# A change to a kernel

A Trainium2 kernel in raw Bass. Each change is traced through the code before it is run; then its result is given, and at the end why.

## The inputs

From the reference program:

~~~python
D_MODEL = 1024
BATCH = 1
SEQ = 512
DEPTH = 2
N_EVEN = (DEPTH + 1) // 2
N_ODD = DEPTH // 2
EPS = 1e-6
GDN_HEADS = D_MODEL // 256
GDN_DK = 128
GDN_DV = 128
GDN_CONV = 4
GDN_CHUNK = 64
SB_HEADS = D_MODEL // 128
SB_DH = 64
SB_BLOCK = 128
RET_HEADS = D_MODEL // 256
RET_DK = 256
RET_DV = 512
RET_CHUNK = 128
ROPE_BASE = 10000.0
FFN_HIDDEN = ((8 * D_MODEL // 3 + 255) // 256) * 256
GDN_QK = GDN_HEADS * GDN_DK
GDN_VW = GDN_HEADS * GDN_DV
SB_W = SB_HEADS * SB_DH
HYB_SPLITS = (GDN_QK, GDN_QK, GDN_VW, GDN_VW, GDN_HEADS, GDN_HEADS, SB_W, SB_W, SB_W)
HYB_IN = sum(HYB_SPLITS)
CONV_CH = 2 * GDN_QK + GDN_VW
MIX_W = GDN_VW + SB_W
RET_QK = RET_HEADS * RET_DK
RET_VW = RET_HEADS * RET_DV
RET_SPLITS = (RET_QK, RET_QK, RET_VW, RET_VW)
RET_IN = sum(RET_SPLITS)
HEAD_DIM = 64
MOBA_HEADS = 8
MOBA_BLOCK = 256
MOBA_TOPK = 3
MOBA_QCHUNK = 16
DIFF_HEADS = 4
DIFF_HEAD_DIM = 64
DIL_HEADS = 8
DIL_CONFIGS = ((128, 1), (512, 4), (2048, 16))
DIL_BLOCK = 128
def setup_inputs(seed=0):
    out = dict(first_inputs(seed))
    for name, value in second_inputs(seed + 1).items():
        if name != "x":
            out[name + "_2"] = value
    return out
def setup_inputs(seed=0):
    import zlib
    import numpy as np
    out = dict(_drawn_inputs(seed))
    spreads = {}
    factors = {'sb_q_norm': 5.977,
     'sb_k_norm': 6.518,
     'even_norm1_2': 3.061,
     'diff_subln_2': 4.568,
     'odd_norm1_2': 8.0,
     'mla_q_norm_2': 8.0,
     'mla_kv_norm_2': 8.0,
     'ffn_norm_2': 2.99,
     'ffn_conv_b_2': 4.285}
    for name, (base, spread) in spreads.items():
        noise = np.random.default_rng([zlib.crc32(name.encode()), seed]).standard_normal(out[name].shape)
        drawn = base * np.exp(spread * noise) if base else spread * noise
        out[name] = __import__('jax').numpy.asarray(drawn.astype(out[name].dtype))
    for name, factor in factors.items():
        out[name] = (out[name] * factor).astype(out[name].dtype)
    return out
~~~

## The kernel

This version passes the check below. Parts that the changes do not touch are left out, as marked.

~~~python
from contextlib import ExitStack
import numpy as np
import concourse.bass as bass
from concourse import mybir
F32 = mybir.dt.float32
F32R = mybir.dt.float32r
ALU = mybir.AluOpType
ACT = mybir.ActivationFunctionType
P = 128
T = 512
NEG = -1.0e30
ADD, SUB, MUL, MAX, MIN = ALU.add, ALU.subtract, ALU.mult, ALU.max, ALU.min
# ... lines 13 to 22 left out
MOD = {"nm0": 0, "nf0": 24, "nm1": 48, "nf1": 72}
GATE = {"hyb": 16, "s0": 40, "ret": 64, "s1": 88, "even": None, "c0": None, "odd": None, "c1": None}
NEXT = {"s1": "en", "even": "fn0", "c0": "on", "odd": "fn1"}
STAGES = ["hyb", "s0", "ret", "s1", "even", "c0", "odd", "c1"]
SHARED = {name: sem for sem, names in {
    "pe_delta": "l2_sum gate_turned token_gate_sum decay by_token products level half halfT pw new po kv go_sum",
    "act_delta": "l2_sq l2_rs_ln l2_rs token_gate_act dec_exp decayed kbg y nw vn go_sq go_t go_rs_ln go_rs silu pre_out",
    "dve_delta": "conv l2 gate_rows ab token_gate beta kb qd dec vb kdec lt at mask0 triT tri state go",
# ... lines 31 to 36 left out
    "pool_latent": "lq_lo lk_lo",
    "act_heads": "pexp pt_act lam_exp o_sqr o_rs_ln o_rs",
    "dve_heads": "smax nmax rden weights pt_dve lam_mul lam_sum lam rden_lam sub qk",
    "pe_heads": "score turned pv o_sq bias_mm",
    "act_retention": "pv_sq rs_o_ln rs_o g",
# ... lines 42 to 48 stand in the diff
        return lambda *args, **kw: self
class Line:
    def __init__(self, who, e, events, sems):
        self.who, self.e, self.events, self.sems = who, e, events, sems
        self.n, self.passed, self.table = {}, {}, None
    def up(self, signal, *event, by=1):
        sem = SHARED.get(signal, signal)
        self.n[sem] = self.n.get(sem, 0) + by
        if self.sems is None:
            assert self.events.setdefault(signal, (self.who, {}))[0] == self.who, signal
            assert event not in self.events[signal][1], (signal, event)
            self.events[signal][1][event] = self.n[sem]
            return None, by
        return self.sems[sem], by
    def also(self, signal, *event):
        if self.sems is None:
            self.events[signal][1][event] = self.n[SHARED.get(signal, signal)]
    def dma(self, signal, *event):
        return self.up(signal, *event, by=16)
    def wait_ge(self, signal, *event):
        if self.sems is None:
            return
        sem, count = SHARED.get(signal, signal), self.events[signal][1][event]
        if self.passed.get(sem, 0) < count:
            self.passed[sem] = count
            self.e.wait_ge(self.sems[sem], count)
class Memory:
# ... lines 76 to 82 left out
        self.raw = [sb(f"raw{i}", 2048) for i in range(3)]
        self.whi = [sb(f"whi{i}", 2048, F32R) for i in range(2)]
        self.wlo = [sb(f"wlo{i}", 2048, F32R) for i in range(2)]
# ... lines 86 to 94 left out
        self.mod = sb("mod", 96)
        self.acol = sb("acol", 16)
        self.csil = sb("csil", 8)
        self.sacc = sb("sacc", T)
        self.rs = sb("rs", T)
        self.tmp = [sb(f"tmp{i}", T)[:, :] for i in range(2)]
        self.ada = [sb(f"ada{i}", 256)[:, :] for i in range(2)]
        self.FN = 11040
        self.F = sb("F", self.FN)
        self.ps = [ctx.enter_context(nc.psum_tensor(f"ps{i}", [P, T], F32)) for i in range(8)]
        self.plan = slab_order()
        self.at = {(name, j): n for n, (name, j, _) in enumerate(self.plan)}
        n = len(HYBRID_SLABS) + 2
        self.slot = [i % 2 if i < n else (2, n % 2, (n + 1) % 2)[(i - n) % 3] for i in range(len(self.plan))]
# ... lines 109 to 112 left out
    def col(self, name, i=0, n=1):
        return self.cols[:, COLS[name] + i:COLS[name] + i + n]
    def xc(self, n):
        return self.x[:, n * T:(n + 1) * T]
    def h(self, k):
        return self.hh[:, k * T:(k + 1) * T], self.hl[:, k * T:(k + 1) * T]
# ... lines 119 to 122 left out
    def f(self, at, n=T):
        assert at + n <= self.FN
        return self.F[:, at:at + n]
    def w(self, n):
        name, j, size = self.plan[n]
        kc = KC.get(name[:-1] if name[-2:] in ("t0", "t1") else name, 8)
        cut = lambda a: a[n % 2][:, 0:size].rearrange("p (k n) -> p k n", k=kc)
        return cut(self.whi), cut(self.wlo)
KC = {"mluq": 2, "mlukv": 1, **{f"{t}{l}out": 11 for t in ("fs", "fc") for l in range(2)}}
def sp_slab(e, s, m, n):
# ... lines 133 to 136 left out
    if m.slot_before[n] is not None:
        s.wait_ge("wlo", m.slot_before[n])
    elif i == 2:
        s.wait_ge("o_lo", "hyb", 3)
    e.dma_start(m.raw[i][:, 0:size], m.dram[name][j]).then_inc(*s.dma(f"raw{i}", n))
def act_slab(e, s, m, n):
    if n >= len(m.plan):
        return
    size = m.plan[n][2]
    s.wait_ge(f"raw{m.slot[n]}", n)
    if n >= 2:
        s.wait_ge("tile", n - 2, "all")
    e.activation(m.whi[n % 2][:, 0:size], m.raw[m.slot[n]][:, 0:size], ACT.Copy).then_inc(*s.up("whi", n))
def dve_slab(e, s, m, n):
    if n >= len(m.plan):
        return
    size = m.plan[n][2]
    s.wait_ge(f"raw{m.slot[n]}", n)
    if n >= 2:
        s.wait_ge("tile", n - 2, "all")
    s.wait_ge("whi", n)
    e.tensor_tensor(m.wlo[n % 2][:, 0:size], m.raw[m.slot[n]][:, 0:size], m.whi[n % 2][:, 0:size].bitcast(F32), SUB).then_inc(*s.up("wlo", n))
def mm(e, out, l, r, start=True, stop=True):
    return e.matmul(out, l, r, start=start, stop=stop, skip_group_check=True)
def mm3(e, out, lh, ll, rh, rl, start, stop):
    mm(e, out, lh, rh, start, False)
    mm(e, out, ll, rh, False, False)
    return mm(e, out, lh, rl, False, stop)
# ... lines 165 to 168 left out
def pe_tiles(e, s, m, n, banks, src, ready):
    s.wait_ge("wlo", n)
    hi, lo = m.w(n)
    kc = hi.shape[1]
    for k in range(kc):
        ready(k)
        for c, b in enumerate(banks):
            t = mm3(e, m.ps[b][:, :], hi[:, k, c * P:(c + 1) * P], lo[:, k, c * P:(c + 1) * P], *src(k), k == 0, k == kc - 1)
# ... lines 177 to 180 left out
    s.also("tile", n, "all")
def table(e, s, func):
    if func in (ACT.Exp, ACT.Ln) and s.table != "natural_log_exp_and_others":
        s.table = "natural_log_exp_and_others"
        e.preload_act_table_set(s.table)
    elif func in (ACT.Silu, ACT.Gelu, ACT.Sigmoid):
        s.table = str(func)
    return func
# ... lines 189 to 194 stand in the diff
        s.wait_ge(f"x_in{n}", n)
    else:
        s.wait_ge("x", st, n)
    if n == 0:
        e.activation(m.sacc[:, :], x, ACT.Square).then_inc(*s.up("sq", st, n))
    else:
# ... lines 201 to 208 stand in the diff
        if n > 1:
# ... lines 210 to 220 stand in the diff
    s.wait_ge("sq", st, 6)
    mm(e, m.ps[bank][:, :], m.k("ones"), m.tmp[1], False, False)
    s.wait_ge("sq", st, 7)
    mm(e, m.ps[bank][:, :], m.k("ones"), m.tmp[0], False, True).then_inc(*s.up("squares", st))
def pe_squares_by_token(e, s, m, st, bank):
    for c in range(4):
        for n, part in enumerate((m.sacc[:, :], m.tmp[1], m.tmp[0])):
            t = mm(e, m.ps[bank][:, c:c + 1], part[:, c * P:(c + 1) * P], m.k("ones")[:, 0:1], n == 0, n == 2)
    t.then_inc(*s.up("squares_tok", st))
def act_rsqrt(e, s, m, out, ps, scale, signal, *event):
    e.activation(out, ps, table(e, s, ACT.Ln), scale=scale, bias=m.eps[:, 0:1]).then_inc(*s.up(signal + "_ln", *event))
    s.wait_ge(signal + "_ln", *event)
    e.activation(out, out, table(e, s, ACT.Exp), scale=-0.5).then_inc(*s.up(signal, *event))
def act_rs(e, s, m, st, bank):
    s.wait_ge("squares", st)
    act_rsqrt(e, s, m, m.rs[:, :], m.ps[bank][:, :], 1.0 / 1024, "rs", st)
# ... lines 237 to 255 stand in the diff
                    s.wait_ge("h_lo_pool", gain, n - 4)
            e.scalar_tensor_tensor(out=slot(n), in0=m.xc(n), scalar=m.acol[:, n:n + 1], in1=m.rs[:, :], op0=MUL, op1=MUL).then_inc(*s.up("normed", gain, n))
        if n and (n - 1) % 2 == 0:
# ... lines 259 to 270 stand in the diff
            e.activation(a, a, ACT.Identity, bias=b).then_inc(*s.up("h_sum", gain, n))
def pool_norm(e, s, m, gain):
    for n in range(1, 8, 2):
        a, (hi, lo) = m.f(m.FN - T * (n % 4 + 1)), m.h(n)
        s.wait_ge("h_sum", gain, n)
        e.tensor_tensor(lo, a, hi.bitcast(F32), SUB).then_inc(*s.up("h_lo_pool", gain, n))
def h_ready(s, gain):
    def ready(k):
        s.wait_ge("h_lo_pool" if gain in MOD and k % 2 else "h_lo", gain, k)
    return ready
def dve_ada(e, s, m, w, acc, key):
    w = w.rearrange("p (k n) -> p k n", k=8)
    a = m.ada[acc][:, 0:w.shape[2]]
    for k in range(8):
        if k:
            s.wait_ge("ada_k", *key, k - 1)
            e.scalar_tensor_tensor(out=a, in0=w[:, k, :], scalar=m.csil[:, k:k + 1], in1=a, op0=MUL, op1=ADD).then_inc(*s.up("ada_k", *key, k))
        else:
            s.wait_ge("csil")
            e.tensor_scalar(a, w[:, 0, :], m.csil[:, 0:1], None, MUL).then_inc(*s.up("ada_k", *key, 0))
        if k == 3:
            yield
def pe_ada(e, s, m, acc, n, bank, key, done="ada_k"):
    s.wait_ge(done, *key, 7)
    for c in range(n):
        t = mm(e, m.ps[bank][:, c:c + 1], m.ada[acc][:, c * P:(c + 1) * P], m.k("ones")[:, 0:1])
    t.then_inc(*s.up("ada_sum", *key))
def dve_ada_bias(e, s, m, col, n, bank, signal, key):
    s.wait_ge(signal, *key)
    e.tensor_tensor(m.mod[:, col:col + n], m.ps[bank][:, 0:n], m.col("adab", col, n), ADD).then_inc(*s.up("mod", *key))
# ... lines 301 to 310 left out
def sp_start(e, s, m):
    for n in range(4, 8):
        e.dma_start(m.xc(n), m.dram["x"][n]).then_inc(*s.dma(f"x_in{n}", n))
    for j in FIRST:
        if j == 3:
            sp_slab(e, s, m, 0)
        e.dma_start(first_slab(m, j), m.dram["ada0"][j]).then_inc(*s.dma(f"first{j}"))
    sp_slab(e, s, m, 1)
def act_start(e, s, m):
    e.dma_start(m.cols[:, :], m.dram["cols"]).then_inc(*s.dma("cols"))
    for n in range(4):
        e.dma_start(m.xc(n), m.dram["x"][n]).then_inc(*s.dma(f"x_in{n}", n))
    s.wait_ge("cols")
    s.wait_ge("eps")
    e.activation(m.csil[:, :], m.col("c", 0, 8), table(e, s, ACT.Silu)).then_inc(*s.up("csil"))
# ... lines 326 to 337 left out
def act_row(e, s, m, i):
# ... lines 339 to 341 left out
    e.activation(first_row(m, i), m.ps[1 + i % 2][0:1, 0:256], ACT.Copy).then_inc(*s.up("mod_row", i))
def act_start_norm(e, s, m, i):
    for n in (2 * i, 2 * i + 1):
        a, hi, b = m.f(m.FN - T * (n % 4 + 1)), m.h(n)[0], m.mod[:, n:n + 1]
        s.wait_ge("normed", "nm0", n)
        e.activation(hi, a, ACT.Identity, bias=b).then_inc(*s.up("h_hi", "nm0", n))
# ... lines 348 to 350 left out
def dve_start(e, s, m):
    s.wait_ge("cols")
    for what in ("scale 0", "scale 1", "norm 0", "scale 2", "norm 1", "norm 2", "slab 0", "scale 3", "norm 3"):
# ... lines 354 to 357 left out
        elif what == "scale":
            s.wait_ge(f"first{4 + i}")
            if i >= 2:
                s.wait_ge("ada_sum", "first", i - 2)
# ... lines 362 to 364 left out
def dve_start_norm(e, s, m, i):
    slot = lambda n: m.f(m.FN - T * (n % 4 + 1))
    at, a = 2 * i, m.acol[:, 2 * i:2 * i + 2]
    dve_ada_bias(e, s, m, 8 + at, 2, 3 + i % 2, "ada_sum", ("first", i))
    s.wait_ge("mod_turn", i)
    e.tensor_tensor(m.mod[:, at:at + 2], m.ps[5 + i % 2][:, 0:2], m.col("adab", at, 2), ADD).then_inc(*s.up("mod", "shift", i))
    s.wait_ge("mod", "first", i)
    e.scalar_tensor_tensor(out=a, in0=m.mod[:, 8 + at:10 + at], scalar=1.0, in1=m.col("nm0", at, 2), op0=ADD, op1=MUL).then_inc(*s.up("acol", "nm0", i))
    s.wait_ge("acol", "nm0", i)
    s.wait_ge("mod", "shift", i)
    s.wait_ge("rs", None)
    for n in (at, at + 1):
        s.wait_ge(f"x_in{n}", n)
        if i >= 2:
            s.wait_ge("h_hi", "nm0", n - 4)
            if n % 2:
                s.wait_ge("h_lo_pool", "nm0", n - 4)
        e.scalar_tensor_tensor(out=slot(n), in0=m.xc(n), scalar=m.acol[:, n:n + 1], in1=m.rs[:, :], op0=MUL, op1=MUL).then_inc(*s.up("normed", "nm0", n))
    s.wait_ge("h_hi", "nm0", at)
    hi, lo = m.h(at)
    e.scalar_tensor_tensor(out=lo, in0=slot(at), scalar=m.mod[:, at:at + 1], in1=hi.bitcast(F32), op0=ADD, op1=SUB).then_inc(*s.up("h_lo", "nm0", at))
# ... lines 386 to 392 left out
def pe_start(e, s, m):
    s.wait_ge("const")
    s.wait_ge("csil")
    for what in ("shift 0", "squares 0", "shift 1", "scale 0", "turn 0", "shift 2", "scale 1", "turn 1", "scale 2", "turn 2",
# ... lines 397 to 401 left out
        elif what == "shift":
            s.wait_ge(f"first{i}")
# ... lines 404 to 413 left out
def pe_start_scale(e, s, m, i):
    if i >= 2:
        s.wait_ge("mod", "first", i - 2)
    pe_ada(e, s, m, i % 2, 2, 3 + i % 2, ("first", i))
def pe_start_turn(e, s, m, i):
    if i >= 2:
        s.wait_ge("mod", "shift", i - 2)
# ... lines 421 to 428 left out
            pe_start_turn(e, s, m, 3)
        ready(k)
    return first_ready
FFN = {"s0": ("fs0", 0, False), "s1": ("fs1", 1, False), "c0": ("fc0", 0, True), "c1": ("fc1", 1, True)}
# ... lines 433 to 439 stand in the diff
        s.wait_ge("mod", *MOD_GATE[st])
    x, ps = m.xc(n), m.ps[bank][:, :]
    if gate is None:
        e.tensor_tensor(x, ps, x, ADD).then_inc(*s.up("x", *event))
    else:
# ... lines 445 to 450 stand in the diff
            u = 11 * half + j
            n = m.at[name + "in", u]
            pe_ffn_ada(e, s, m, st, n)
            if u >= 2:
# ... lines 455 to 460 stand in the diff
            if st == "s1" and u in (4,):
                pe_toeplitz(e, s, m)
        def act_ready(k):
            s.wait_ge("gated_lo", st, 11 * half + k)
        for n in range(8):
            slab = m.at[f"{name}out{half}", n]
            pe_ffn_ada(e, s, m, st, slab)
            if n == 0 and half == 0:
                if conv:
                    s.wait_ge("rs", "even" if st == "c0" else "odd")
                if st == "s1":
# ... lines 472 to 476 left out
            run(pe_tiles(e, s, m, slab, (4 + n % 3,), m.o, act_ready))
def act_ffn(e, s, m, st):
    name, l, conv = FFN[st]
    for half in range(2):
# ... lines 481 to 487 stand in the diff
                act_ffn_unit(e, s, m, st, u - 1)
            if j == 10:
                act_ffn_unit(e, s, m, st, u)
        for n in range(8):
            act_slab(e, s, m, m.at[f"{name}out{half}", n] + 1)
# ... lines 493 to 495 left out
def act_ffn_unit(e, s, m, st, u):
    name, l, conv = FFN[st]
    n, j, b = m.at[name + "in", u], u % 11, 2 * (u % 2)
    a = m.f(T1 + T * (u % 2))
    if conv:
        s.wait_ge("conv", st, u)
        if u >= 2:
# ... lines 503 to 512 stand in the diff
    e.activation(m.o(j)[0], m.f(T2 + T * (u % 2)), ACT.Copy).then_inc(*s.up("gated_hi", st, u))
def dve_ffn(e, s, m, st):
    name, l, conv = FFN[st]
    for half in range(2):
# ... lines 517 to 524 stand in the diff
                dve_toeplitz(e, s, m)
            if j == 10:
                dve_ffn_unit(e, s, m, st, u)
# ... lines 528 to 533 stand in the diff
            dve_residual(e, s, m, st, slab, 0, n, 4 + n % 3, GATE[st], (st, n) if half else (st, "half", n))
    dve_x(e, s, m, st, 7)
def dve_ffn_unit(e, s, m, st, u):
    name, l, conv = FFN[st]
    n, b = m.at[name + "in", u], 2 * (u % 2)
    a, out = m.f(T1 + T * (u % 2)), m.f(T2 + T * (u % 2))
    if conv:
        c, g = m.f(CS + T * (u % 2)), m.f(GS + T * (u % 2))
        w = [m.col(f"fcw{l}", 22 * k + u) for k in range(3)]
        s.wait_ge("tile", n, 0)
        s.wait_ge("rs", "even" if st == "c0" else "odd")
        if u >= 2:
            s.wait_ge("conv", st, u - 2)
        e.tensor_tensor(g, m.ps[b][:, :], m.rs[:, :], MUL).then_inc(*s.up("gate_g", st, u))
        s.wait_ge("gate_g", st, u)
        if u >= 2:
            s.wait_ge("gate", st, u - 2)
        e.tensor_scalar(c, g, w[2], m.col(f"fcb{l}", u), MUL, ADD).then_inc(*s.up("conv_k", st, u, 0))
        for k in (1, 2):
            s.wait_ge("conv_k", st, u, k - 1)
# ... lines 554 to 559 stand in the diff
    if u >= 2:
        s.wait_ge("gated_hi", st, u - 2)
        s.wait_ge("gated_lo", st, u - 2)
    e.tensor_tensor(out, m.ps[b + 1][:, :], a, MUL).then_inc(*s.up("gated", st, u))
def pool_ffn(e, s, m, st):
    name, l, conv = FFN[st]
    for u in range(22):
        if st == "s1" and u == 0:
            e.dma_start(m.f(TOEP, 640)[0:34, :], m.dram["onehot"]).then_inc(*s.dma("onehot"))
            e.dma_start(m.f(TOEP + 640, 20)[0:34, :], m.dram["relb"]).then_inc(*s.dma("relb"))
        if conv:
            a = m.f(T1 + T * (u % 2))
            s.wait_ge("gate", st, u)
            e.tensor_tensor(a, a, m.rs[:, :], MUL).then_inc(*s.up("gate_rs", st, u))
        s.wait_ge("gated_hi", st, u)
        hi, lo = m.o(u % 11)
        e.tensor_tensor(lo, m.f(T2 + T * (u % 2)), hi.bitcast(F32), SUB).then_inc(*s.up("gated_lo", st, u))
# ... lines 577 to 581 left out
def sp_ffn(e, s, m, st):
    name = FFN[st][0]
    first = m.at[name + "in", 0]
    for n in range(first, first + 38):
        sp_slab(e, s, m, n + 2)
        if st == "s0":
            i = n - first
            for k in ((0, 1, 2) if i == 0 else (i + 2,)):
                if k < len(ADA_F):
                    if k >= 3:
                        s.wait_ge("ada_k", "f", k - 3, 7)
                    l, j = ADA_F[k]
                    e.dma_start(m.f(2048 * (k % 3), 2048), m.dram[f"ada{l}"][j]).then_inc(*s.dma(f"ada_in{k % 3}", k))
def dve_ffn_ada(e, s, m, st, n):
    i = n - m.at["fs0in", 0]
    if st != "s0":
        return
    if 0 < i <= len(ADA_F):
        l, j = ADA_F[i - 1]
        dve_ada_bias(e, s, m, 48 * l + 2 * j, 2, 7, "ada_sum", ("f", i - 1))
    if i < len(ADA_F):
        s.wait_ge(f"ada_in{i % 3}", i)
        if i >= 2:
            s.wait_ge("ada_sum", "f", i - 2)
        run(dve_ada(e, s, m, m.f(2048 * (i % 3), 2048), i % 2, ("f", i)))
def pe_ffn_ada(e, s, m, st, n):
    i = n - m.at["fs0in", 0] - 1
    if st == "s0" and 0 <= i < len(ADA_F):
        if i:
            s.wait_ge("mod", "f", i - 1)
# ... lines 612 to 621 left out
def mix_bank(st, j, c):
    return (0 if st == "hyb" else 4) + 2 * (j % 2) + c
# ... lines 624 to 627 left out
        run(pe_tiles(e, s, m, m.at[name, j], [mix_bank(st, j, c) for c in range(2)], m.o, ready))
def act_mix_out(e, s, m, st, name, *half):
    for j in range(4):
        act_slab(e, s, m, m.at[name, j] + 1)
        if not half and j:
            act_x(e, s, m, st, 2 * j - 2)
            act_x(e, s, m, st, 2 * j - 1)
    if not half:
        act_x(e, s, m, st, 6)
        act_x(e, s, m, st, 7)
# ... lines 638 to 643 stand in the diff
        if not half:
            dve_x(e, s, m, st, 2 * j)
            dve_x(e, s, m, st, 2 * j + 1)
# ... lines 647 to 657 stand in the diff
def ret_slabs(h):
    return [("retqk", 2 * h), ("retqk", 2 * h + 1), ("retv", 2 * h), ("retv", 2 * h + 1), ("retg", 2 * h), ("retg", 2 * h + 1)]
def pe_tok(e, s, m, n, banks, free, first=0, width=256):
    s.wait_ge("wlo", n)
    hi, lo = m.w(n)
    kc = hi.shape[1]
    for t in range(4):
        free(t)
        for k in range(kc):
            h = [a[:, t * P:(t + 1) * P] for a in m.h(k)]
            i = mm3_left(e, m.ps[banks[t]][:, 0:width], *h, hi[:, k, first:first + width], lo[:, k, first:first + width], k == 0, k == kc - 1)
# ... lines 669 to 671 left out
    s.also("tile", n, "all")
def pe_ret(e, s, m):
    ready = h_ready(s, "nm1")
    for h in range(4):
        qk = [m.at["retqk", 2 * h + n] for n in range(2)]
        for n in range(2):
            b = 2 * n
# ... lines 679 to 684 stand in the diff
                if j:
                    s.wait_ge("a", h, t)
                elif h == 2:
                    s.wait_ge("x", "ret", "half", 4 + t)
                elif h and t:
                    s.wait_ge("g", "ret", 4 * h - 4 + t)
                elif h:
                    s.wait_ge("rs_o", "ret", h - 1)
# ... lines 693 to 696 left out
        for c in range(4):
            s.wait_ge(V_BY[c % 2], "ret", h, 0, c)
# ... lines 699 to 703 left out
        for c in range(4):
            s.wait_ge(V_BY[c % 2], "ret", h, 1, c)
# ... lines 706 to 710 left out
        for j in range(2):
            b = 4 + 2 * j
            run(pe_tiles(e, s, m, m.at["retg", 2 * h + j], (b, b + 1), m.h, ready))
            if j == 0:
                s.wait_ge("o_acc", h, 3)
                s.wait_ge("g", "ret", 4 * h)
                mm(e, m.ps[4][:, :], m.k("ones"), m.f(R_M1)).then_inc(*s.up("o_sq", h))
        if h % 2:
            def o_ready(k):
                s.wait_ge("o_lo", "ret", 4 * (h - 1) + k)
            s.wait_ge("g", "ret", 4 * h + 3)
            s.wait_ge("rs_o", "ret", h)
            pe_mix_out(e, s, m, "ret", f"reto{h // 2}", o_ready, *(() if h == 3 else ("half",)))
# ... lines 724 to 730 stand in the diff
            v = m.f(R_V, 2048).rearrange("p (c n) -> p c n", c=4)
            if h and j == 0:
                s.wait_ge("pv", h - 1, 3)
            for t in (1, 3):
                s.wait_ge("tile", n, t)
                e.activation(v[:, t, 256 * j:256 * j + 256], m.ps[4 + t][:, 0:256], ACT.Copy).then_inc(*s.up("v_act", "ret", h, j, t))
        act_slab(e, s, m, m.at["retg", 2 * h] + 1)
# ... lines 738 to 744 left out
        for j in range(2):
            n = m.at["retg", 2 * h + j]
            if j:
                act_slab(e, s, m, n + 1)
                s.wait_ge("o_sq", h)
                act_rsqrt(e, s, m, m.f(R_M2), m.ps[4][:, :], 1.0 / 512, "rs_o", "ret", h)
            for c in range(2):
                d = 2 * j + c
                s.wait_ge("tile", n, c)
                if h:
                    s.wait_ge("o_lo", "ret", 4 * h - 4 + d)
                e.activation(m.f(R_O + T * d), m.ps[4 + d][:, :], table(e, s, ACT.Silu)).then_inc(*s.up("g", "ret", 4 * h + d))
        for d in range(4):
            s.wait_ge("on", "ret", 4 * h + d)
            if h == 2:
                s.wait_ge("tile", m.at["reto0", 3], "all")
# ... lines 761 to 777 stand in the diff
                s.wait_ge("o_sq", h - 1)
                s.wait_ge("on", "ret", 4 * h - 1)
            e.tensor_tensor(m1, p1, cos, MUL).then_inc(*s.up("rot_mul", h, n, 0))
            s.wait_ge("tile", i, 1)
            e.tensor_tensor(m2, p2, sin, MUL).then_inc(*s.up("rot_mul", h, n, 1))
            if h:
                s.wait_ge("scores", h - 1, 3)
            e.tensor_tensor(x2, p1, sin, MUL).then_inc(*s.up("rot_mul", h, n, 2))
            s.wait_ge("rot", h, 2 * n)
            e.tensor_tensor(m1, p2, cos, MUL).then_inc(*s.up("rot_mul", h, n, 3))
        v = m.f(R_V, 2048).rearrange("p (c n) -> p c n", c=4)
        for j in range(2):
            n = m.at["retv", 2 * h + j]
            dve_slab(e, s, m, n + 1)
            if h and j == 0:
                s.wait_ge("pv", h - 1, 3)
            for t in (0, 2):
                s.wait_ge("tile", n, t)
                e.tensor_copy(v[:, t, 256 * j:256 * j + 256], m.ps[4 + t][:, 0:256]).then_inc(*s.up("v_dve", "ret", h, j, t))
# ... lines 797 to 805 left out
        for d in range(4):
            o = m.f(R_O + T * d)
            s.wait_ge("pv_sq", h, d)
            s.wait_ge("g", "ret", 4 * h + d)
            e.tensor_tensor(o, m.ps[d][:, :], o, MUL).then_inc(*s.up("o", "ret", 4 * h + d))
            s.wait_ge("rs_o", "ret", h)
            s.wait_ge("o", "ret", 4 * h + d)
            e.tensor_tensor(o, o, m2, MUL).then_inc(*s.up("on", "ret", 4 * h + d))
        if h % 2:
            dve_mix_out(e, s, m, "ret", f"reto{h // 2}", *(() if h == 3 else ("half",)))
def pool_ret(e, s, m):
    s.wait_ge("ada_k", "f", 27, 7)
    e.dma_start(m.f(R_COS), m.dram["rcos"]).then_inc(*s.dma("rcos"))
    e.dma_start(m.f(R_SIN), m.dram["rsin"]).then_inc(*s.dma("rsin"))
    m1, m2 = m.f(R_M1), m.f(R_M2)
    for h in range(4):
# ... lines 822 to 824 left out
        for n in range(2):
# ... lines 826 to 829 left out
            e.tensor_tensor(x1, m1, m2, SUB).then_inc(*s.up("rot", h, 2 * n))
            s.wait_ge("rot_mul", h, n, 3)
            e.tensor_tensor(x2, x2, m1, ADD).then_inc(*s.up("rot", h, 2 * n + 1))
        for d in range(1, 4):
# ... lines 834 to 836 left out
            e.tensor_tensor(m1, m1, m2, ADD).then_inc(*s.up("o_acc", h, d))
        for d in range(4):
            hi, lo = m.o(4 * (h % 2) + d)
            s.wait_ge("o_hi", "ret", 4 * h + d)
            e.tensor_tensor(lo, m.f(R_O + T * d), hi.bitcast(F32), SUB).then_inc(*s.up("o_lo", "ret", 4 * h + d))
# ... lines 842 to 852 left out
    def __init__(self, key, slot, stat, before, slot_before, pt_before, place=PLACE, pt=0, second=None, turn_before=None):
        self.key, self.slot, self.stat, self.place, self.pt, self.second = key, slot, stat, place, pt, second or key
        self.before, self.slot_before, self.pt_before = before, slot_before, pt_before
        self.turn_before = turn_before or pt_before
    def p(self, m, c=None):
        at = self.slot * 1280
# ... lines 859 to 861 left out
    def st(self, m, i, c=None):
        at = A_ST + 16 * self.stat + 4 * i
# ... lines 864 to 896 left out
        e.activation(g.p(m, c), g.p(m, c), table(e, s, ACT.Exp), bias=g.st(m, 1, c), accum_out=g.st(m, 2, c)).then_inc(*s.up("pexp", *g.key, c))
# ... lines 898 to 967 left out
def pe_h64(e, s, m, st):
    qk, v, bias, follow, prev = H64[st]
# ... lines 970 to 1005 left out
def act_h64(e, s, m, st):
    qk, v, bias, follow, prev = H64[st]
# ... lines 1008 to 1039 left out
    e.scalar_tensor_tensor(out=a[:, 0:T], in0=m.ps[0][:, :], scalar=0.125, in1=m.rs[:, :], op0=MUL, op1=MUL).then_inc(*s.up("qk", st, p, 0))
    s.wait_ge("tile", n, 1)
    e.tensor_tensor(a[:, T:2 * T], m.ps[1][:, :], m.rs[:, :], MUL).then_inc(*s.up("qk", st, p, 1))
def dve_h64(e, s, m, st):
    qk, v, bias, follow, prev = H64[st]
# ... lines 1045 to 1074 left out
def pool_h64(e, s, m, st):
    bias = H64[st][2]
# ... lines 1077 to 1083 left out
def sp_h64(e, s, m, st):
    qk, v, bias, follow, prev = H64[st]
# ... lines 1086 to 1090 left out
def diff_group(h, n):
    key = lambda i, k: ("diff", i, k) if i >= 0 else None
    if n:
        slot, last = 2, key(h - 1, 0)
    else:
        slot, last = h % 2, key(h - 2, 0)
# ... lines 1097 to 1233 left out
def pool_diff_out(e, s, m, h):
    hi, lo = m.o(4 + h)
# ... lines 1236 to 1244 left out
    before = ("mla", h - 1) if h else None
# ... lines 1246 to 1297 left out
def pe_mla_up(e, s, m, p):
# ... lines 1299 to 1314 left out
    hi, lo = m.w(kv)
# ... lines 1316 to 1545 left out
    at, ready, free = [0] * 5, [0.0, 1.0, 1.0, 13.0, 1.0], {"pe": 0.0, "act": 0.0, "dve": 0.0, "pool": 0.0, "dma": 0.0}
    order, slabs, before, held, last, done = [], [], {}, False, None, set()
# ... lines 1548 to 1568 left out
        for engine, us in beside:
            free[engine] = max(free[engine], now) + us
        for engine, us in work:
# ... lines 1572 to 1602 left out
def gdn_u(m, h):
    if h % 2 == 0:
        return [m.f(H_U + T * n) for n in range(7)] + [m.rs[:, :]]
    raw = [m.raw[2][:, T * n:T * n + T] for n in range(4)]
# ... lines 1607 to 1660 left out
def dve_conv(e, s, m, h, i, k):
# ... lines 1662 to 1665 left out
        e.tensor_scalar(out, a, w, None, MUL).then_inc(*s.up("conv", h, i, 0))
    else:
        s.wait_ge("conv", h, i, k - 1)
        e.scalar_tensor_tensor(out=out[:, k:], in0=a[:, 0:T - k], scalar=w, in1=out[:, k:], op0=MUL, op1=ADD).then_inc(*s.up("conv", h, i, k))
# ... lines 1670 to 1692 left out
def gate(m, name):
# ... lines 1694 to 1701 left out
    run(pe_tiles(e, s, m, n, (0,), m.h, h_ready(s, "nm0")))
# ... lines 1703 to 1767 left out
def pe_gdn_head(e, s, m, h):
    qT, kT, vT, sg = gdn_bufs(m, h)
    tmp, kbT, qdT, kbg, kdec, vb, M1, dec = gdn_u(m, h)
    S, vn, ident = M1[:, 0:P], [M1[:, P:2 * P], M1[:, 2 * P:3 * P]], m.k("ident")
# ... lines 1772 to 1811 left out
        half = lambda ap, n: ap.rearrange("p (b two s) -> p b two s", two=2, s=1 << v)[:, :, n, :]
# ... lines 1813 to 1850 left out
def act_gdn_head(e, s, m, h):
    qT, kT, vT, sg = gdn_bufs(m, h)
    tmp, kbT, qdT, kbg, kdec, vb, M1, dec = gdn_u(m, h)
# ... lines 1854 to 1894 left out
def dve_gdn_head(e, s, m, h):
    qT, kT, vT, sg = gdn_bufs(m, h)
    tmp, kbT, qdT, kbg, kdec, vb, M1, dec = gdn_u(m, h)
    S = M1[:, 0:P]
# ... lines 1899 to 1928 left out
    e.tensor_tensor(dec, B[:, :], dec, MUL).then_inc(*s.up("at", h))
# ... lines 1930 to 1938 left out
        half = lambda ap, n: ap.rearrange("p (b two s) -> p b two s", two=2, s=1 << v)[:, :, n, :]
# ... lines 1940 to 2132 left out
def dve_stick(e, s, m):
# ... lines 2134 to 2143 left out
    for p in range(4):
# ... lines 2145 to 2154 left out
        for hh in range(2):
# ... lines 2156 to 2180 left out
            hi, lo = m.o(4 + p)
# ... lines 2182 to 2254 left out
def hyb_ready(s, m):
    pe_dense_free(s, m, m.at["hybo", 0])
    def ready(k):
        if k < 4:
            s.wait_ge("o_lo", "hyb", k)
# ... lines 2260 to 2262 left out
def slab_order():
# ... lines 2264 to 2267 left out
        for half in range(2):
# ... lines 2269 to 2278 left out
    for st in ("even", "odd"):
        qk, v, _, follow, _ = H64[st]
# ... lines 2281 to 2305 left out
    def ready(k):
        s.wait_ge("o_lo_dve", "odd", k)
    return ready
def pe_all(e, s, m):
# ... lines 2310 to 2320 stand in the diff
    pe_mix_out(e, s, m, "even", "eveno", even_ready(s))
    pe_ffn(e, s, m, "c0")
    pe_h64(e, s, m, "odd")
# ... lines 2324 to 2339 stand in the diff
    act_mix_out(e, s, m, "even", "eveno")
    act_ffn(e, s, m, "c0")
    act_h64(e, s, m, "odd")
    act_mla(e, s, m)
    act_mix_out(e, s, m, "odd", "oddo")
    act_ffn(e, s, m, "c1")
    act_rs(e, s, m, "c1", 3)
    for n in range(1, 8, 2):
        s.wait_ge("final", n)
        e.dma_start(m.dram["out"][n], m.xc(n)).then_inc(*s.dma("out1", n))
def dve_all(e, s, m):
# ... lines 2351 to 2361 stand in the diff
    dve_mix_out(e, s, m, "even", "eveno")
    dve_ffn(e, s, m, "c0")
    dve_h64(e, s, m, "odd")
    dve_mla(e, s, m)
    dve_mix_out(e, s, m, "odd", "oddo")
    dve_ffn(e, s, m, "c1")
    s.wait_ge("rs", "c1")
    for n in range(8):
        e.scalar_tensor_tensor(out=m.xc(n), in0=m.xc(n), scalar=m.col("fin", n), in1=m.rs[:, :], op0=MUL, op1=MUL).then_inc(*s.up("final", n))
def pool_all(e, s, m):
    pool_start(e, s, m)
    pool_hybrid(e, s, m)
    pool_mix_out(e, s, m, "hyb")
    pool_norm(e, s, m, "nf0")
    pool_ffn(e, s, m, "s0")
    pool_norm(e, s, m, "nm1")
# ... lines 2378 to 2391 left out
def sp_all(e, s, m):
# ... lines 2393 to 2406 left out
    for n in range(0, 8, 2):
        s.wait_ge("final", n)
        e.dma_start(m.dram["out"][n], m.xc(n)).then_inc(*s.dma("out0", n))
# ... lines 2410 to 2412 left out
def network(nc, dram):
    with ExitStack() as ctx:
# ... lines 2415 to 2418 left out
        sems = {name: ctx.enter_context(nc.semaphore(f"s_{name}")) for name in sorted({SHARED.get(name, name) for name in events})}
# ... lines 2420 to 2438 left out
    I, J = i[:, None], i[None, :]
# ... lines 2440 to 2557 left out
~~~

## The check

Each version is built for the chip and then run in the instruction-level simulator with its race detector on. The run must end, and the outputs must be finite and agree with the reference within bounds. A version can fail by a data race, a semaphore race, a deadlock, NaN or inf, wrong values, a read of memory that it has not written, or a refusal by the build. The simulator fills memory that was never written with NaN and refuses most reads of bytes that still belong to an earlier tile.

## Change 1, to the kernel above

~~~diff
--- before.py
+++ after.py
@@ -42,7 +42,7 @@
     "dve_retention": "rot_mul a o on",
     "pool_retention": "rot o_acc",
     "act_norm": "sq rs_ln rs rcol_ln rcol",
-    "dve_conv": "gate_g conv_k",
+    "dve_conv": "gate_g conv_k first_gate first_up first_qk shift_col",
 }.items() for name in names.split()}
 class Dry:
     def __getattr__(self, _):
@@ -189,6 +189,8 @@
 def run(steps):
     for _ in steps:
         pass
+def next_gain(m, st, n):
+    return m.col(NEXT[st], n) if st in NEXT else m.acol[:, n:n + 1]
 def act_x(e, s, m, st, n):
     x = m.xc(n)
     if st is None:
@@ -201,8 +203,10 @@
         if n > 2:
             s.wait_ge("sacc", st, n - 2)
         e.activation(m.tmp[(n + 1) % 2], x, ACT.Square).then_inc(*s.up("sq", st, n))
-    if st in NEXT:
-        e.activation(m.h(n)[0], x, ACT.Copy, scale=m.col(NEXT[st], n)).then_inc(*s.up("h_hi", st, n))
+    if st in NEXT or st in MODULATED:
+        if st in MODULATED:
+            s.wait_ge("acol", MODULATED[st], 1)
+        e.activation(m.h(n)[0], x, ACT.Copy, scale=next_gain(m, st, n)).then_inc(*s.up("h_hi", st, n))
 def pool_x(e, s, m, st, n):
     if 0 < n < 6:
         s.wait_ge("sq", st, n)
@@ -210,11 +214,11 @@
             s.wait_ge("sacc", st, n - 1)
         e.tensor_tensor(m.sacc[:, :], m.sacc[:, :], m.tmp[(n + 1) % 2], ADD).then_inc(*s.up("sacc", st, n))
 def dve_x(e, s, m, st, n):
-    if st in NEXT:
+    if st in NEXT or st in MODULATED:
         s.wait_ge("h_hi", st, n)
         s.wait_ge("x", st, n)
         hi, lo = m.h(n)
-        e.scalar_tensor_tensor(out=lo, in0=m.xc(n), scalar=m.col(NEXT[st], n), in1=hi.bitcast(F32), op0=MUL, op1=SUB).then_inc(*s.up("h_lo", st, n))
+        e.scalar_tensor_tensor(out=lo, in0=m.xc(n), scalar=next_gain(m, st, n), in1=hi.bitcast(F32), op0=MUL, op1=SUB).then_inc(*s.up("h_lo", st, n))
 def pe_squares(e, s, m, st, bank):
     s.wait_ge("sacc", st, 5)
     mm(e, m.ps[bank][:, :], m.k("ones"), m.sacc[:, :], True, False)
@@ -237,19 +241,53 @@
 def act_rs_by_token(e, s, m, st, bank):
     s.wait_ge("squares_tok", st)
     act_rsqrt(e, s, m, m.acol[:, 12:16], m.ps[bank][:, 0:4], 1.0 / 1024, "rcol", st)
-def dve_norm(e, s, m, st, gain):
+def dve_gain(e, s, m, gain):
     at, a = MOD[gain], m.acol[:, 0:8]
-    slot = lambda n: m.f(m.FN - T * (n % 4 + 1))
     s.wait_ge("mod", *MOD_ALL[gain])
     e.tensor_scalar(a, m.mod[:, at + 8:at + 16], 1.0, None, ADD).then_inc(*s.up("acol", gain, 0))
     s.wait_ge("acol", gain, 0)
     e.tensor_tensor(a, a, m.cols[:, COLS[gain]:COLS[gain] + 8], MUL).then_inc(*s.up("acol", gain, 1))
     s.wait_ge("acol", gain, 1)
+def dve_shift_sums(e, s, m, st, n):
+    at = MOD[MODULATED[st]]
+    s.wait_ge(f"raw{m.slot[n]}", n)
+    w = m.raw[m.slot[n]][:, :].rearrange("p (k n) -> p k n", k=8)
+    a = m.ada[0]
+    for k in range(8):
+        if k:
+            s.wait_ge("ada_k", "shift", st, k - 1)
+            t = e.scalar_tensor_tensor(out=a, in0=w[:, k, :], scalar=m.mod[:, at + k:at + k + 1], in1=a, op0=MUL, op1=ADD)
+        else:
+            t = e.tensor_scalar(a, w[:, 0, :], m.mod[:, at:at + 1], None, MUL)
+        t.then_inc(*s.up("ada_k", "shift", st, k))
+def pe_first_slab(e, s, m, st, n):
+    s.wait_ge("wlo", n)
+    hi, lo = m.w(n)
+    for k in range(8):
+        if k == 3:
+            s.wait_ge("x", st, 7)
+            pe_squares(e, s, m, st, 3)
+            pe_ada(e, s, m, 0, 2, 2, ("shift", st))
+        s.wait_ge("h_lo", st, k)
+        for c in range(2):
+            t = mm3(e, m.ps[c][:, :], hi[:, k, c * P:(c + 1) * P], lo[:, k, c * P:(c + 1) * P], *m.h(k), k == 0, k == 7)
+            if k == 7:
+                t.then_inc(*s.up("tile", n, c))
+        if k < 7:
+            t.then_inc(*s.up("first_k", st, k))
+    s.also("tile", n, "all")
+def pe_first_free(s, st):
+    s.wait_ge("rs_ln", st)
+    s.wait_ge("shift_col", st)
+def dve_norm(e, s, m, st):
+    gain = MODULATED[st]
+    at, c = MOD[gain], m.acol[:, 8:10]
+    slot = lambda n: m.f(m.FN - T * (n % 4 + 1))
+    s.wait_ge("ada_sum", "shift", st)
+    e.tensor_copy(c, m.ps[2][:, 0:2]).then_inc(*s.up("shift_col", st))
     s.wait_ge("rs", st)
     for n in range(9):
         if n < 8:
-            if st is None:
-                s.wait_ge(f"x_in{n}", n)
             if n >= 4:
                 s.wait_ge("h_hi", gain, n - 4)
                 if (n - 4) % 2:
@@ -259,12 +297,16 @@
             hi, lo = m.h(n - 1)
             s.wait_ge("h_hi", gain, n - 1)
             e.scalar_tensor_tensor(out=lo, in0=slot(n - 1), scalar=m.mod[:, at + n - 1:at + n], in1=hi.bitcast(F32), op0=ADD, op1=SUB).then_inc(*s.up("h_lo", gain, n - 1))
-def act_norm(e, s, m, st, gain):
+def act_norm(e, s, m, st, first):
+    gain = MODULATED[st]
     at = MOD[gain]
-    s.wait_ge("mod", *MOD_ALL[gain])
     for n in range(8):
         a, hi, b = m.f(m.FN - T * (n % 4 + 1)), m.h(n)[0], m.mod[:, at + n:at + n + 1]
         s.wait_ge("normed", gain, n)
+        if n < 7:
+            s.wait_ge("first_k", st, n)
+        else:
+            s.wait_ge("tile", first, "all")
         e.activation(hi, a, ACT.Identity, bias=b).then_inc(*s.up("h_hi", gain, n))
         if n % 2:
             s.wait_ge("h_hi", gain, n)
@@ -433,7 +475,8 @@
 T1, T2, CS, GS, TOEP = 6144, 7168, 8192, 9216, 0
 ADA_F = [(0, j) for j in range(20, 24)] + [(1, j) for j in range(24)]
 MOD_GATE = {"hyb": ("h", 23), "s0": ("f", 3), "ret": ("f", 27), "s1": ("f", 27)}
-MOD_ALL = {"nm0": ("first", 7), "nf0": ("h", 39), "nm1": ("f", 27), "nf1": ("f", 27)}
+MODULATED = {"hyb": "nf0", "s0": "nm1", "ret": "nf1"}
+MOD_ALL = {"nf0": ("h", 39), "nm1": ("f", 27), "nf1": ("f", 27)}
 def dve_residual(e, s, m, st, slab, c, n, bank, gate, event):
     s.wait_ge("tile", slab, c)
     if gate is not None:
@@ -445,6 +488,7 @@
         e.scalar_tensor_tensor(out=x, in0=ps, scalar=m.mod[:, gate + n:gate + n + 1], in1=x, op0=MUL, op1=ADD).then_inc(*s.up("x", *event))
 def pe_ffn(e, s, m, st):
     name, l, conv = FFN[st]
+    prev = {"s0": "hyb", "s1": "ret"}.get(st)
     ready = h_ready(s, {"s0": "nf0", "s1": "nf1", "c0": "even", "c1": "odd"}[st])
     for half in range(2):
         for j in range(11):
@@ -455,6 +499,11 @@
                 s.wait_ge("gate_g" if conv else "gate", st, u - 2)
                 s.wait_ge("gated", st, u - 2)
             b = 2 * (u % 2)
+            if prev and u == 0:
+                pe_first_slab(e, s, m, prev, n)
+                continue
+            if prev and u == 1:
+                pe_first_free(s, prev)
             run(pe_tiles(e, s, m, n, (b, b + 1), m.h, ready))
             if conv and u == 0:
                 pe_squares(e, s, m, "even" if st == "c0" else "odd", 4)
@@ -481,7 +530,8 @@
         for j in range(11):
             u = 11 * half + j
             n = m.at[name + "in", u]
-            act_slab(e, s, m, n + 1)
+            if conv or u:
+                act_slab(e, s, m, n + 1)
             if conv and u == 0:
                 act_rs(e, s, m, "even" if st == "c0" else "odd", 4)
             if j:
@@ -503,10 +553,14 @@
             s.wait_ge("gated", st, u - 2)
         e.activation(a, m.f(CS + T * (u % 2)), table(e, s, ACT.Gelu)).then_inc(*s.up("gate", st, u))
     else:
-        s.wait_ge("tile", n, 0)
         if u >= 2:
             s.wait_ge("gated", st, u - 2)
-        e.activation(a, m.ps[b][:, :], table(e, s, ACT.Silu)).then_inc(*s.up("gate", st, u))
+        if u == 0:
+            s.wait_ge("first_gate", st)
+            e.activation(a, a, table(e, s, ACT.Silu), bias=m.acol[:, 8:9]).then_inc(*s.up("gate", st, u))
+        else:
+            s.wait_ge("tile", n, 0)
+            e.activation(a, m.ps[b][:, :], table(e, s, ACT.Silu)).then_inc(*s.up("gate", st, u))
     s.wait_ge("gated", st, u)
     if u >= 11:
         s.wait_ge("tile", m.at[name + "out0", 7], "all")
@@ -517,8 +571,13 @@
         for j in range(11):
             u = 11 * half + j
             n = m.at[name + "in", u]
-            dve_ffn_ada(e, s, m, st, n)
-            dve_slab(e, s, m, n + 1)
+            if conv or u:
+                dve_ffn_ada(e, s, m, st, n)
+                dve_slab(e, s, m, n + 1)
+            else:
+                dve_slab(e, s, m, n + 1)
+                dve_norm(e, s, m, {"s0": "hyb", "s1": "ret"}[st])
+                dve_ffn_ada(e, s, m, st, n)
             if j:
                 dve_ffn_unit(e, s, m, st, u - 1)
             if st == "s1" and u == 5:
@@ -528,6 +587,11 @@
         for n in range(8):
             slab = m.at[f"{name}out{half}", n]
             dve_ffn_ada(e, s, m, st, slab)
+            if half and st in MODULATED:
+                if n == 0:
+                    dve_gain(e, s, m, MODULATED[st])
+                elif n == 7:
+                    dve_shift_sums(e, s, m, st, slab + 1)
             dve_slab(e, s, m, slab + 1)
             if half and n:
                 dve_x(e, s, m, st, n - 1)
@@ -554,6 +618,16 @@
             t = e.scalar_tensor_tensor(out=c[:, k:], in0=g[:, 0:T - k], scalar=w[2 - k], in1=c[:, k:], op0=MUL, op1=ADD)
             t.then_inc(*(s.up("conv_k", st, u, 1) if k == 1 else s.up("conv", st, u)))
         s.wait_ge("gate_rs", st, u)
+    elif u == 0:
+        s.wait_ge("tile", n, 0)
+        s.wait_ge("rs", {"s0": "hyb", "s1": "ret"}[st])
+        e.tensor_tensor(a, m.ps[0][:, :], m.rs[:, :], MUL).then_inc(*s.up("first_gate", st))
+        s.wait_ge("tile", n, "all")
+        e.tensor_tensor(out, m.ps[1][:, :], m.rs[:, :], MUL).then_inc(*s.up("first_up", st))
+        s.wait_ge("first_up", st)
+        s.wait_ge("gate", st, u)
+        e.scalar_tensor_tensor(out=out, in0=out, scalar=m.acol[:, 9:10], in1=a, op0=ADD, op1=MUL).then_inc(*s.up("gated", st, u))
+        return
     else:
         s.wait_ge("gate", st, u)
     s.wait_ge("tile", n, "all")
@@ -638,6 +712,11 @@
 def dve_mix_out(e, s, m, st, name, *half):
     for j in range(4):
         n = m.at[name, j]
+        if st in MODULATED and not half:
+            if j == 0:
+                dve_gain(e, s, m, MODULATED[st])
+            elif j == 3:
+                dve_shift_sums(e, s, m, st, n + 1)
         dve_slab(e, s, m, n + 1)
         for c in range(2):
             dve_residual(e, s, m, st, n, c, 2 * j + c, mix_bank(st, j, c), GATE[st], (st, *half, 2 * j + c))
@@ -647,11 +726,10 @@
 def pool_mix_out(e, s, m, st):
     for n in range(8):
         pool_x(e, s, m, st, n)
-def pe_between(e, s, m, st):
-    pe_squares(e, s, m, st, 5 if st == "hyb" else 3)
-def act_between(e, s, m, st, gain):
-    act_rs(e, s, m, st, 5 if st == "hyb" else 3)
-    act_norm(e, s, m, st, gain)
+def act_between(e, s, m, st, first):
+    act_slab(e, s, m, first + 1)
+    act_rs(e, s, m, st, 3)
+    act_norm(e, s, m, st, first)
 R_COS, R_SIN, R_DM, R_Q, R_M1, R_M2, R_O, R_V, R_A = 0, 512, 1024, 1536, 3584, 4096, 4608, 6656, 8704
 V_BY = ("v_dve", "v_act")
 R_AS = [R_A, R_A + 512, R_A + 896, R_A + 1152]
@@ -679,6 +757,11 @@
             if h:
                 s.wait_ge("o", "ret", 4 * h - 4 + 2 * n)
                 s.wait_ge("o", "ret", 4 * h - 3 + 2 * n)
+            if h == 0 and n == 0:
+                pe_first_slab(e, s, m, "s0", qk[n])
+                continue
+            if h == 0:
+                pe_first_free(s, "s0")
             run(pe_tiles(e, s, m, qk[n], (b, b + 1), m.h, ready))
         def v_free(j):
             def free(t):
@@ -724,7 +807,8 @@
 def act_ret(e, s, m):
     for h in range(4):
         for n in range(2):
-            act_slab(e, s, m, m.at["retqk", 2 * h + n] + 1)
+            if h or n:
+                act_slab(e, s, m, m.at["retqk", 2 * h + n] + 1)
         for j in range(2):
             n = m.at["retv", 2 * h + j]
             act_slab(e, s, m, n + 1)
@@ -761,17 +845,33 @@
             e.activation(m.o(4 * (h % 2) + d)[0], m.f(R_O + T * d), ACT.Copy).then_inc(*s.up("o_hi", "ret", 4 * h + d))
         if h % 2:
             act_mix_out(e, s, m, "ret", f"reto{h // 2}", *(() if h == 3 else ("half",)))
+def dve_first_queries(e, s, m, i):
+    for c in range(2):
+        a = m.tmp[c]
+        s.wait_ge("tile", i, c)
+        e.tensor_tensor(a, m.ps[c][:, :], m.rs[:, :], MUL).then_inc(*s.up("first_qk", c, 0))
+        s.wait_ge("first_qk", c, 0)
+        e.tensor_scalar(a, a, m.acol[:, 8 + c:9 + c], None, ADD).then_inc(*s.up("first_qk", c, 1))
+        s.wait_ge("first_qk", c, 1)
+    return m.tmp
 def dve_ret(e, s, m):
     cos, sin, m1, m2 = m.f(R_COS), m.f(R_SIN), m.f(R_M1), m.f(R_M2)
-    s.wait_ge("rcos")
-    s.wait_ge("rsin")
     for h in range(4):
         for n in range(2):
             i, b = m.at["retqk", 2 * h + n], 2 * n
-            dve_slab(e, s, m, i + 1)
             x2 = m.f(R_Q + T * (2 * n + 1))
             p1, p2 = m.ps[b][:, :], m.ps[b + 1][:, :]
-            s.wait_ge("tile", i, 0)
+            if h or n:
+                if h:
+                    dve_slab(e, s, m, i + 1)
+                s.wait_ge("tile", i, 0)
+            else:
+                dve_slab(e, s, m, i + 1)
+                dve_norm(e, s, m, "s0")
+                dve_slab(e, s, m, i + 2)
+                p1, p2 = dve_first_queries(e, s, m, i)
+                s.wait_ge("rcos")
+                s.wait_ge("rsin")
             if n:
                 s.wait_ge("rot", h, 1)
             elif h:
@@ -2310,11 +2410,8 @@
     pe_start(e, s, m)
     pe_hybrid(e, s, m)
     pe_mix_out(e, s, m, "hyb", "hybo", hyb_ready(s, m))
-    pe_between(e, s, m, "hyb")
     pe_ffn(e, s, m, "s0")
-    pe_between(e, s, m, "s0")
     pe_ret(e, s, m)
-    pe_between(e, s, m, "ret")
     pe_ffn(e, s, m, "s1")
     pe_h64(e, s, m, "even")
     pe_diff(e, s, m)
@@ -2324,16 +2421,16 @@
     pe_mla(e, s, m)
     pe_mix_out(e, s, m, "odd", "oddo", odd_ready(s))
     pe_ffn(e, s, m, "c1")
-    pe_between(e, s, m, "c1")
+    pe_squares(e, s, m, "c1", 3)
 def act_all(e, s, m):
     act_start(e, s, m)
     act_hybrid(e, s, m)
     act_mix_out(e, s, m, "hyb", "hybo")
-    act_between(e, s, m, "hyb", "nf0")
+    act_between(e, s, m, "hyb", m.at["fs0in", 0])
     act_ffn(e, s, m, "s0")
-    act_between(e, s, m, "s0", "nm1")
+    act_between(e, s, m, "s0", m.at["retqk", 0])
     act_ret(e, s, m)
-    act_between(e, s, m, "ret", "nf1")
+    act_between(e, s, m, "ret", m.at["fs1in", 0])
     act_ffn(e, s, m, "s1")
     act_h64(e, s, m, "even")
     act_diff(e, s, m)
@@ -2351,11 +2448,8 @@
     dve_start(e, s, m)
     dve_hybrid(e, s, m)
     dve_mix_out(e, s, m, "hyb", "hybo")
-    dve_norm(e, s, m, "hyb", "nf0")
     dve_ffn(e, s, m, "s0")
-    dve_norm(e, s, m, "s0", "nm1")
     dve_ret(e, s, m)
-    dve_norm(e, s, m, "ret", "nf1")
     dve_ffn(e, s, m, "s1")
     dve_h64(e, s, m, "even")
     dve_diff(e, s, m)
~~~

### Trace

1. Hunks in order.
- `SHARED`: four names join `dve_conv`.
- `next_gain`, `act_x`, `dve_x`: stages hyb, s0, ret now write `m.h(n)` as x times `acol`.
- `dve_norm` splits into `dve_gain` (`acol[0:8]`), `dve_shift_sums` (raw slab, `ada[0]`) and a remainder using `acol[8:10]` and bank 2.
- `pe_first_slab`: banks 0, 1; squares in bank 3; shift sums in bank 2; new semaphore `first_k`.
- `act_norm`: waits `first_k`, drops the `mod` wait.
- `MOD_ALL` loses nm0.
- FFN: u = 0 is finished on DVE with `rs` and `acol[8:10]`; slab calls move.
- `dve_mix_out`: gain at j = 0, shift sums at j = 3.
- `between`: act only, bank 3.
- Retention: h = 0, n = 0 goes through `m.tmp`.

2. Algebra. W^T(x·gain·rs + shift) = rs·W^T(x·gain) + W^T shift. `rs` is [P, T] along tokens; the shift term is per output row. `dve_shift_sums` sums over k with raw viewed as 8 × 256, and `pe_ada` reduces partitions into two [P, 1] columns. u = 0 computes silu(ps0·rs + acol8) and (ps1·rs + acol9)·a. Queries get ·rs + `acol[8 + c]`. The values match.

3. Who writes `acol` before `act_x` reads it? `s.wait_ge("acol", MODULATED[st], 1)` follows `dve_gain`, issued at j = 0 or n = 0 before the residuals. `dve_gain` waits mod ("f", 27): in s0 that bias runs at i = 28, and out1's n = 0 is i = 11 + 8 + 11 = 30, so it is earlier on DVE. For hyb ("h", 39) the writer sits in omitted hybrid lines; `dve_mix_out` has no ada work, so it is not behind the wait within this function. For ret the call is under `not half`, so only h = 3. Rewriting `acol` later: ACT's reads end with `h_hi`, which `dve_x` waits.

4. Can writing `m.h(n)` at hyb n = 0 overtake PE reads of the old h? `act_x` waits x(hyb, 0), which waits the hybo tile. The Trainium skill says MATMULs complete in program order, so earlier h-reading slabs are over. The same holds for fs0in before out1 and retg before reto1. `dve_x` writes lo after `h_hi`. Closed for printed readers.

5. Banks for hyb: `mix_bank` gives j = 2 banks 0, 1 and j = 3 banks 2, 3. Does the first slab overwrite banks 0, 1 before j = 2's residual reads? `pe_first_slab` begins with `s.wait_ge("wlo", n)`; that wlo is issued on DVE at j = 3, after both j = 2 residuals. Banks 2 and 3 are touched at k = 3 after `s.wait_ge("x", st, 7)`, the j = 3, c = 1 residual. For s0 the out banks are 4 to 6 and ada uses 7; for ret, mix banks are 4 to 7. No collision. The `start` in banks 2 and 3 does not clear banks 0 and 1, since the zero region is one bank.

6. Next use of banks 2, 3: u = 1, or retqk 1, calls `pe_first_free`, which waits `rs_ln` (ACT's read of bank 3) and `shift_col` (DVE's read of bank 2). Banks 0, 1 at u = 2: waits gate 0 and gated 0; gated follows both DVE reads. In retention the omitted lines reuse them, but `rot_mul` comes after `first_qk` on DVE, so any old wait covers the new reads.

7. Deadlock, hyb to s0. PE at k = 3 needs x 7, sacc 5, sq 6 and 7, and ada_k shift 7. ACT supplies squares in `act_mix_out` before `act_between`. DVE supplies shift sums at j = 3, then residuals, then `dve_x` 7. ACT's `act_slab(first + 1)` needs tile first − 1, already issued. DVE's `dve_slab(first + 1)` needs that whi. `dve_norm` then waits ada_sum and rs, which PE and ACT reach. k = 4 to 7 need only h_lo. No cycle.

8. Retention slabs: DVE does i + 1, norm, i + 2, where i + 2 waits whi(i + 2). ACT issues it in `act_ret` n = 1 after `act_norm`, which needs normed, first_k and the first tile, all given earlier. n = 1 skips `dve_slab` since i + 2 is done. ACT: first + 1 in between, h = 0, n = 0 skipped. The counts agree. `rcos` follows `pool_norm` on Pool and precedes its DVE wait without a cycle.

9. h overwrite. `act_norm` writes hi(n) after first_k n, or the tile for n = 7, which is signalled on the second bank's last matmul. lo is written by DVE after `h_hi`, by Pool after `h_sum`. Its dropped mod wait: ACT waits normed, which DVE issues after waiting mod. Closed.

10. Same-engine read of `acol[8:10]` after `tensor_copy`: the skill warns that the DRAIN that follows every DVE op by itself does not make this safe. No `shift_col` wait stands on DVE. However `shift_col`, `first_up` and `first_qk` share `dve_conv`; waiting `first_up`, or `first_qk` (0, 0), asks a later count and so covers it. ACT's bias is covered by `first_gate`. The `a` operand is covered through gate, and `out` through `first_up`.

11. `ada[0]`: before shift sums, s0 has waited ada_sum f 27, after f 26; afterwards `dve_norm` waits ada_sum shift before `dve_ffn_ada` i = 0 rewrites it. The call was moved after the norm, which this needs. Raw: the next DMA into that slot waits wlo(first), issued after the shift sums on the same strict FIFO engine.

12. `tmp`: PE's squares read it; `dve_first_queries` follows the rs wait, which follows squares. The next writer is `act_x` ret, after DVE's x. F: norm slots 8992 to 11040 against R_A from 8704: scores come after slab 2, which waits all of h, so slot readers are finished. T1 and T2, 6144 to 8192, miss the slots; ADA loads end at 6144.

13. Legality: PSUM reads take one PSUM input per DVE instruction; GpSimd gains no PSUM operand; bias and scale are [P, 1]. `MOD_ALL["nm0"]` has no printed user left. One new semaphore appears; the total cannot be formed.

14. Nothing traced reaches a failure. The riskiest access is the first slab's write to banks 0, 1 beside hyb residuals, closed by `s.wait_ge("wlo", n)`; next is the `acol[8:10]` read, closed by the shared `dve_conv` count. The forecast is a pass, with the doubt in omitted hybrid lines.

Verdict before the run: it passes the check (chance of passing: 82 in 100).

### Result

The version passed the check. It also gave the right result on a Trainium2 chip.

## Why change 1 passed

A near version failed with a data race:

~~~text
PsumBankConflict: PSUM bank conflict (core 0): PE WRITE(ps3) and the earlier DVE READ(ps3) both use PSUM bank 3, partitions 0-31, and nothing orders them: the earlier instruction is DVE instruction #420 and engine PE is only synchronized with DVE instructions through #418.
[cut]
~~~

From that version to this one:

~~~diff
--- before.py
+++ after.py
@@ -266,4 +266,5 @@
     for k in range(8):
         if k == 3:
+            s.wait_ge("x", st, 7)
             pe_squares(e, s, m, st, 3)
             pe_ada(e, s, m, 0, 2, 2, ("shift", st))
@@ -856,6 +857,4 @@
 def dve_ret(e, s, m):
     cos, sin, m1, m2 = m.f(R_COS), m.f(R_SIN), m.f(R_M1), m.f(R_M2)
-    s.wait_ge("rcos")
-    s.wait_ge("rsin")
     for h in range(4):
         for n in range(2):
@@ -872,4 +871,6 @@
                 dve_slab(e, s, m, i + 2)
                 p1, p2 = dve_first_queries(e, s, m, i)
+                s.wait_ge("rcos")
+                s.wait_ge("rsin")
             if n:
                 s.wait_ge("rot", h, 1)
~~~

The easiest place to break is in `pe_first_slab`, where TensorE writes banks 3 and 2 at `k == 3` while the previous stage's residuals may still be read from them. In stage hyb, `mix_bank` puts j = 3 in banks 2 and 3, so the residual with c = 1 reads `ps3` on the Vector engine. The line `s.wait_ge("x", st, 7)` stands before `pe_squares(e, s, m, st, 3)` and waits for that last residual. `pe_ada` into bank 2 comes after it as well.

The near version lacks this line. Its message names a PE write of `ps3` against an earlier DVE read of `ps3`, with PE synchronized only through an earlier DVE instruction. The pair is likely the hyb residual of n = 7 and the first squares matmul. The `sq` waits inside `pe_squares` come too late: its first matmul waits only for `sacc` 5, which does not depend on x 7.

The rule is in the message and in the Trainium skill's PSUM page: two engines on one bank and quadrant must be ordered. The later place of the `rcos` and `rsin` waits does not bear on this conflict.

Banks 0 and 1 are kept by `s.wait_ge("wlo", n)`, since that split follows the j = 2 residuals in Vector order.

The trace in hindsight. The forecast was right. Step 5 decided it: it names `s.wait_ge("x", st, 7)` as the cover for banks 2 and 3, and the near version fails where that line is absent. Step 14 ranks banks 0 and 1 as riskiest, while the near failure was in bank 3; the closing lines it quotes do hold.

In step 11, f 26 is the last ADA use of `ada[0]`, since index 27 uses `ada[1]`.

Steps 3, 6 and 13 leaned on omitted lines: the hybrid `mod` writer, the retention slab body and the semaphore total. The pass settles these for the simulator, and the chip run gave the right result.

To carry over. When a matmul into a scratch bank is moved into the middle of the next slab, check that a wait before its first write covers the last Vector read of that bank by the previous stage, not merely waits placed before later matmuls of the group.
